# A change to a kernel

A Trainium2 kernel in Tile. Each change is traced through the code before it is run; then its result is given, and at the end why.

## The inputs

From the reference program:

~~~python
D_MODEL = 1024
BATCH = 1
SEQ = 1024
DEPTH = 1
N_META = 16
SSM_WIDTH = D_MODEL // 2
SSM_GROUP = 16
SSM_GROUPS = SSM_WIDTH // SSM_GROUP
SSM_STATE = 64
MLSTM_WIDTH = D_MODEL // 2
MLSTM_HEADS = 4
MLSTM_HEAD_DIM = MLSTM_WIDTH // MLSTM_HEADS
MLSTM_CHUNK = 64
QK_CONV = 4
FFN_DIM = 2816
FFN_CONV = 3
NORM_EPS = 1e-6
PAD_LOG_INPUT_GATE = -1e4
IN_WIDTHS = (SSM_WIDTH, MLSTM_WIDTH, MLSTM_WIDTH, MLSTM_WIDTH, MLSTM_WIDTH, MLSTM_HEADS, MLSTM_HEADS, D_MODEL, D_MODEL)
IN_SPLITS = tuple(int(s) for s in np.cumsum(IN_WIDTHS)[:-1])
N_IN = int(sum(IN_WIDTHS))
HEAD_DIM = 64
D_MIX = D_MODEL
RWKV_WIDTH = D_MIX // 2
ATTN_WIDTH = D_MIX - RWKV_WIDTH
RWKV_HEADS = RWKV_WIDTH // HEAD_DIM
ATTN_HEADS = ATTN_WIDTH // HEAD_DIM
W_LORA = max(32, int(round(1.8 * RWKV_WIDTH ** 0.5 / 32)) * 32)
A_LORA = max(32, int(round(1.8 * RWKV_WIDTH ** 0.5 / 32)) * 32)
G_LORA = max(32, int(round(0.6 * RWKV_WIDTH ** 0.8 / 32)) * 32)
ATTN_COLS = 3 * ATTN_WIDTH
def setup_inputs(seed=0):
    out = dict(first_inputs(seed))
    for name, value in second_inputs(seed + 1).items():
        if name != "x":
            out[name + "_2"] = value
    return out
def setup_inputs(seed=0):
    import zlib
    import numpy as np
    out = dict(_drawn_inputs(seed))
    spreads = {}
    factors = {}
    for name, (base, spread) in spreads.items():
        noise = np.random.default_rng([zlib.crc32(name.encode()), seed]).standard_normal(out[name].shape)
        drawn = base * np.exp(spread * noise) if base else spread * noise
        out[name] = jnp.asarray(drawn.astype(out[name].dtype))
    for name, factor in factors.items():
        out[name] = (out[name] * factor).astype(out[name].dtype)
    return out
~~~

## The kernel

This version passes the check below. Parts that the changes do not touch are left out, as marked.

~~~python
import math
from contextlib import ExitStack, contextmanager
import concourse.bass as bass
import concourse.tile as tile
from concourse import mybir
from concourse._compat import with_exitstack
F32 = mybir.dt.float32
F32R = mybir.dt.float32r
I32 = mybir.dt.int32
AF = mybir.ActivationFunctionType
ALU = mybir.AluOpType
AX = mybir.AxisListType
PSUM = bass.MemoryType.PSUM
DRAM = bass.MemoryType.DRAM
P = 128
D = 1024
KD = 8
NM = 16
T1 = 1040
T2 = 1024
NCK = 130
FF = 2816
NF = 22
EPS = 1e-6
MAGIC = 12582912.0
TWO_PI = 6.283185307179586
P1 = 6.28125
P2 = TWO_PI - P1
NEG = -1.0e30
NT = 256
# ... lines 31 to 37 stand in the diff
HF = 514
CHF = [(12, 268), (268, 526), (526, 782), (782, 1040)]
CH2 = [(0, 512), (512, 1024)]
TOK = [(0, 16)] + [(16 + 128 * i, 144 + 128 * i) for i in range(8)]
FFN_TAGS = dict(XE=3, WC=1, WU=2, RW=2, SH=6, SL=6, SS=2)
class Build:
    def __init__(self, ctx, tc, I, out, dbg=None):
        self.tc, self.nc, self.I, self.out, self.dbg = tc, tc.nc, I, out, dbg or {}
        self.const = ctx.enter_context(tc.tile_pool(name="const", bufs=1))
        self.glob = ctx.enter_context(tc.tile_pool(name="glob", bufs=1))
        self.tags = {"XHa": (self.glob, 4), "XHb": (self.glob, 4), "XLa": (self.glob, 4), "XLb": (self.glob, 4), "R": (self.glob, 1), "T": (self.glob, 3)}
        self.wp = ctx.enter_context(tc.tile_pool(name="wp", bufs=2))
        for t in ("wraw", "whi", "wlo"):
            self.tags[t] = (self.wp, 2)
        self.dr = ctx.enter_context(tc.tile_pool(name="dr", bufs=1, space=DRAM))
        self.n, self.sm, self.nsq, self.rdg = 0, None, 2, "T"
        self.turn = {"XH": 1, "XL": 1}
    def nm(self, s):
        self.n += 1
        return f"{s}_{self.n}"
    @contextmanager
    def region(self, name, **tags):
        pool = lambda n, b: self.tc.tile_pool(name=n, bufs=b, reuse_waits="tile")
        with pool(name, 1) as p, pool(name + "s", 2) as q, pool(name + "c", 1) as c:
# ... lines 62 to 64 left out
            yield
            self.tags, self.sm, self.const = old
    @contextmanager
    def then(self, outer, first, tags, second):
        with self.region(outer, Y=8), ExitStack() as a, ExitStack() as b:
# ... lines 70 to 74 left out
            yield leave
    def psum(self, ctx):
        self.pp = ctx.enter_context(self.tc.tile_pool(name="ps", bufs=1, space=PSUM))
        self.use, self.nq, self.nmm = {}, 0, 0
        self.big = [f"m{i}" for i in range(NMM)]
    def bank(self, shape, use):
        if use == "m":
            self.nmm += 1
            use = self.big[self.nmm % len(self.big)]
        return self.pp.tile(shape, F32, tag=self.use.get(use, use), name=self.nm("p" + use), bufs=1)
    def slot(self, shape, dtype=F32, name="s", tag="S"):
        if tag in self.turn:
            self.turn[tag] ^= 1
            tag += "ab"[self.turn[tag]]
        pool, n = self.tags[tag]
        return pool.tile(shape, dtype, tag=tag, name=self.nm(name), bufs=n)
    def pack(self, sizes, name="pk", tag="S"):
        t = self.slot([P, SLOT], name=name, tag=tag)
        res, o = [], 0
        for n in sizes:
            res.append(t[:, o:o + n])
# ... lines 96 to 101 left out
    def small(self, shape, dtype=F32, tag="t", bufs=None):
        return self.sm.tile(shape, dtype, tag=tag, name=self.nm(tag), bufs=bufs)
    def mm_ps(self, shape):
        return self.bank(shape, "m")
    def q_ps(self, shape):
        self.nq += 1
        if self.use:
            return self.bank(shape, f"q{self.nq % 2}")
        return self.bank(shape, f"x{self.nq % (8 - NMM)}")
# ... lines 111 to 117 left out
    def dma(self, out, in_):
        self.nc.sync.dma_start(out=out, in_=in_)
    def store(self, out, in_):
        self.nc.scalar.dma_start(out=out, in_=in_)
    def tt(self, o, a, b, op, eng=None):
        (eng or self.nc.vector).tensor_tensor(out=o, in0=a, in1=b, op=op)
    def ts(self, o, a, s1, op0, s2=None, op1=None, eng=None):
        kw = {} if op1 is None else {"op1": op1}
        (eng or self.nc.vector).tensor_scalar(out=o, in0=a, scalar1=s1, scalar2=s2, op0=op0, **kw)
    def stt(self, o, a, s, b, op0, op1):
        self.nc.vector.scalar_tensor_tensor(out=o, in0=a, scalar=s, in1=b, op0=op0, op1=op1)
    def act(self, o, a, f, **kw):
        self.nc.scalar.activation(o, a, f, **kw)
    def split(self, src, shape, name="hl", hi_eng="act", tag=("XH", "XL")):
        hi = self.slot(shape, F32R, name + "h", tag[0])
        lo = self.slot(shape, F32R, name + "l", tag[1])
        self.split_to(hi, lo, src, hi_eng)
        return hi, lo
    def split_to(self, hi, lo, src, hi_eng="act", lo_eng=None):
        if hi_eng == "act":
            self.nc.scalar.copy(hi, src)
        else:
            self.ts(hi, src, 1.0, ALU.mult, eng=self.nc.gpsimd)
        self.tt(lo, src, hi.bitcast(F32), ALU.subtract, eng=lo_eng)
    def weights(self, segs, gain=None):
        kt = max(k + s.shape[0] // P for s, k, _ in segs)
        m = max(c + s.shape[1] for s, _, c in segs)
        raw = self.wp.tile([P, kt, m], F32, tag="wraw", name=self.nm("wraw"))
# ... lines 146 to 153 left out
    def wcol(self, src, c0, m, gain=None):
# ... lines 155 to 157 left out
        nc.tensor.matmul(ps, a[0], b[0], start=start, stop=False, **kw)
        nc.tensor.matmul(ps, a[0], b[1], start=False, stop=False, **kw)
        nc.tensor.matmul(ps, a[1], b[0], start=False, stop=stop, **kw)
    def proj(self, w, rhs, chunks, sink, m0=0, m=P):
# ... lines 162 to 202 left out
    def params(self, specs):
        nc = self.nc
        res, group, rows = {}, [], 0
        def flush():
            nonlocal group, rows
            if not group:
                return
            st = self.wp.tile([P, P], F32, tag="wraw", name=self.nm("pst"))
            if rows < P:
                nc.gpsimd.memset(st, 0.0)
            r = 0
            for _, src, n in group:
                self.dma(out=st[r:r + n, :], in_=src)
                r += n
            ps = self.q_ps([P, P])
            nc.tensor.transpose(ps, st, self.ident)
            t = self.cst([P, rows], name="par")
            nc.vector.tensor_copy(t, ps[:, :rows])
            r = 0
            for name, _, n in group:
                res[name] = t[:, r:r + n]
                r += n
            group, rows = [], 0
# ... lines 226 to 244 left out
    def rstd(self, ps, w, n, out=None):
        nc = self.nc
        nb, bw = self.blocks(w)
# ... lines 248 to 259 left out
    def square_acc(self, acc, src, j, a, b, scale=1.0):
        if j == 0:
            self.act(acc[:, a:b], src, AF.Square, scale=scale)
        else:
            sq = self.small([P, 512], tag="sq", bufs=self.nsq)[:, :b - a]
            self.act(sq, src, AF.Square, scale=scale)
            self.tt(acc[:, a:b], acc[:, a:b], sq, ALU.add, eng=self.nc.gpsimd)
    def square_sum(self, ps, src, start, stop, scale=1.0):
        n = src.shape[1]
        sq = self.small([P, 264], tag="sqs", bufs=3)[:, :n] if n <= 264 else self.small([P, 512], tag="sq", bufs=self.nsq)[:, :n]
        self.act(sq, src, AF.Square, scale=scale)
        self.add_sums(ps, sq, start, stop)
    def rstd_chunk(self, out, acc, a, b, n):
        ps = self.sums_ps()
        self.add_sums(ps, acc[:, a:b], True, True)
        self.rstd(ps, b - a, n, out[:, a:b])
    def load_x(self):
# ... lines 277 to 286 left out
        for g in range(3):
            toks = TOK[3 * g:3 * g + 3]
            g0, g1 = toks[0][0], toks[-1][1]
            for k in range(KD):
# ... lines 291 to 299 left out
                else:
                    sq = self.small([P, 512], tag="sq", bufs=self.nsq)[:, :g1 - g0]
# ... lines 302 to 339 left out
        self.tt(a, ib, rhi.unsqueeze(2).to_broadcast(sh), ALU.mult, eng=g)
        self.tt(b, ib, rlo.unsqueeze(2).to_broadcast(sh), ALU.mult, eng=g)
        self.tt(t, a, b, ALU.add, eng=g)
# ... lines 343 to 346 left out
        self.tt(a, a, b, ALU.add, eng=g)
        self.ts(a, a, 3.1415925, ALU.min, -3.1415925, ALU.max, eng=g)
        self.act(sin, a, AF.Sin, scale=sgn[:, 0:1])
        self.stt(a, a, -1.0, a, ALU.mult, ALU.max)
        self.act(cos, a, AF.Sin, scale=-1.0, bias=self.hpi[:, 0:1])
    def ssm_params(self):
        nc, I, g = self.nc, self.I, self.nc.gpsimd
# ... lines 354 to 358 left out
        st = self.slot([32, 2, 2, 64], name="lst", tag="T")
# ... lines 360 to 362 left out
        ps = self.q_ps([P, 2, G])
# ... lines 364 to 369 left out
        self.dma(out=dt, in_=I["ssm_log_dt"].to_broadcast([P, G]))
# ... lines 371 to 377 left out
        ais, ain, _ = (v9(t) for t in pk[1])
# ... lines 379 to 425 left out
        self.tt(self.bb, b1, zrb, ALU.mult, eng=g)
        self.tt(bt, b2, zib, ALU.mult, eng=g)
        self.tt(self.bb, self.bb, bt, ALU.add, eng=g)
        self.tt(self.bb2, b2, zrb, ALU.mult, eng=g)
        self.tt(bt, b1, zib, ALU.mult, eng=g)
        self.tt(self.bb2, self.bb2, bt, ALU.subtract, eng=g)
# ... lines 432 to 436 left out
        self.c1, self.c2 = (g16(t) for t in self.pack([512, 512], "c12", "Y"))
# ... lines 438 to 455 left out
    def ssm_tables(self, j):
        nc, g = self.nc, self.nc.gpsimd
        gs = slice(8 * j, 8 * j + 8)
# ... lines 459 to 478 left out
        ks = t.rearrange("p a b c -> p a (b c)")[:16]
# ... lines 480 to 508 left out
        self.dma(out=du, in_=us)
# ... lines 510 to 528 left out
        self.tt(sw, sw, sin, ALU.mult, eng=g)
        self.tt(z, z, sw, ALU.add, eng=g)
# ... lines 531 to 536 left out
        self.tt(sw, sw, sin, ALU.mult, eng=g)
# ... lines 538 to 548 left out
        self.dma(out=dy, in_=sw)
# ... lines 550 to 566 left out
        self.dma(out=dst[:, F0:], in_=t[:, F0:])
# ... lines 568 to 577 left out
    def rsqrt_small(self, y, x, t):
        self.ts(y.bitcast(I32), x.bitcast(I32), -0.5, ALU.mult, 1597463007.0, ALU.add)
        for _ in range(3):
            self.tt(t, y, y, ALU.mult)
            self.stt(t, t, -0.5, x, ALU.mult, ALU.mult)
            self.stt(y, t, 1.5, y, ALU.add, ALU.mult)
# ... lines 584 to 587 left out
        ps = self.q_ps([P, 9, 2])
# ... lines 589 to 619 left out
    def gate_math(self):
# ... lines 621 to 627 left out
        self.dma(out=bg, in_=self.I["b_gates"].to_broadcast([P, 8]))
# ... lines 629 to 646 left out
        ps = self.q_ps([P, 2, n])
# ... lines 648 to 652 left out
        pt = self.q_ps([n, P])
# ... lines 654 to 670 left out
        pb = self.q_ps([P, 2, n])
# ... lines 672 to 681 left out
        self.dma(out=dm.rearrange("n h t -> (n h) t"), in_=mr)
# ... lines 683 to 688 left out
        self.act(floor, floor, AF.Exp, scale=-1.0)
# ... lines 690 to 706 left out
        self.act(th, c, AF.Tanh, scale=0.5 / s)
        self.stt(c, th, 1.0, c, ALU.add, ALU.mult)
        self.dma(out=dst, in_=c)
    def mlstm_head(self, h):
        nc, g = self.nc, self.g
        qT, kT = (self.slot([P, T1], name="qk", tag="U") for _ in range(2))
        self.dma(out=qT, in_=self.dq[0, h])
        self.dma(out=kT, in_=self.dq[1, h])
        mb = self.slot([P, T1], name="mb", tag="T")
        self.dma(out=mb[:, :16], in_=g["dm"][0:1, h, 0:16].to_broadcast([P, 16]))
        self.dma(out=mb[:, 16:].rearrange("p (n t) -> p n t", t=P),
                 in_=g["dm"][1:, h, :].unsqueeze(0).to_broadcast([P, 8, P]))
        pT = self.slot([P, T1], name="pT")
# ... lines 720 to 726 left out
        self.tt(qs, qs, qT, ALU.mult, eng=nc.gpsimd)
# ... lines 728 to 745 left out
        ss, r, f, t0 = (self.small([P, 9], tag=t) for t in ("ss", "rr", "ff", "t0"))
# ... lines 747 to 749 left out
        for i, (a, b) in enumerate(TOK):
# ... lines 751 to 756 left out
            sq = self.small([P, 512], tag="sq", bufs=self.nsq)
# ... lines 758 to 779 left out
        to = self.slot([P, T1], name="to", tag="T")
        self.dma(out=to[:, F0:], in_=self.dq[2, h][:, F0:])
# ... lines 782 to 834 left out
    def rows(self, weights, rhs, ch, acc, sink, scale, apart, between={}):
# ... lines 836 to 859 left out
    def mix_out(self, mg, leave):
# ... lines 861 to 878 left out
        def update(a, b, rp, xrs, tag):
            tot = self.sums_ps()
            for j0, xr in zip((0, 4), xrs):
                sq = self.slot([P, 4, 258], name="sq4", tag=tag)[:, :, :b - a]
# ... lines 883 to 893 left out
        def step(i):
            update(*CHF[i], rp[i], residual(*CHF[i], "U", "U"), "T")
            fx.early(CHF[i][0] - F0, CHF[i][1] - F0)
        late = []
# ... lines 898 to 909 left out
    def unit(self, fx, src, c0, dst, fine=False):
        nc, n, pool = self.nc, fx.n, self.nc.gpsimd
        r1 = self.wp.tile([P, 4, 2 * P], F32, tag="wraw", name=self.nm("wra"))
# ... lines 913 to 922 left out
        def piece(a, eng=None):
# ... lines 924 to 927 left out
        self.tt(s1, a21, a22, ALU.add, eng=pool)
        self.tt(s2, s1, a11, ALU.subtract, eng=pool)
        w["s2"] = piece(s2)
        w["s1"] = piece(s1)
        self.tt(a21, a11, a21, ALU.subtract, eng=pool)
        w["s3"] = piece(a21)
        self.tt(a12, a12, s2, ALU.subtract, eng=pool)
        w["s4"] = piece(a12)
        w["a22"] = piece(a22, pool)
        ch = [(0, 256), (256, n)] if fine or n > 512 else [(0, n)]
        acc = {}
        def prod(bank, wn, xn, start=False, stop=True):
# ... lines 940 to 971 left out
        self.nb = 0
# ... lines 973 to 994 left out
    def down(self, hid, w_down, y, last, each=None, after=None, between=None):
        nc = self.nc
        def load(f):
            g = self.slot([P, T2], name="hid", tag="T")
            self.dma(out=g, in_=hid[f])
            gh, gl, wh, wl = (self.slot(s, F32R, "dn", t) for s in ([P, T2], [P, KD, P]) for t in ("XH", "XL"))
            nc.scalar.copy(gh, g)
            self.tt(gl, g, gh.bitcast(F32), ALU.subtract, eng=nc.gpsimd)
            raw = self.wp.tile([P, KD, P], F32, tag="wraw", name=self.nm("wd")) if f % 2 else self.slot([P, KD, P], name="wd", tag="RW")
            self.dma(out=raw, in_=w_down[f * P:f * P + P, :].rearrange("f (k m) -> f k m", m=P))
            self.split_to(wh, wl, raw)
            return (gh, gl), (wh, wl)
# ... lines 1007 to 1025 left out
        nc, I, par = self.nc, self.I, self.par
# ... lines 1027 to 1030 left out
        self.dx2 = self.dram([KD, P, T2], "dx2")
# ... lines 1032 to 1077 left out
        self.dma(out=self.mixl, in_=self.I["rwkv_shift_mix_2"][:, 1664:1696].rearrange("o p -> p o"))
# ... lines 1079 to 1092 left out
    def lora_weights(self):
# ... lines 1094 to 1097 left out
        for i, nme in enumerate(("w_lora_up_2", "a_lora_up_2")):
            raw = self.slot([96, 512], name="lr", tag="V")
# ... lines 1100 to 1104 left out
    def out_gate(self):
        nc = self.nc
        self.dbon = self.dram([4, P, 2, T2], "dbon")
        raw = self.slot([96, 512], name="lr", tag="V")
        self.dma(out=raw, in_=self.I["g_lora_up_2"][0])
        lg = self.slot([96, 2, 512], F32R, "lg", "J")
        self.split_to(lg[:, 0], lg[:, 1], raw)
        for a, b in CH2:
            raw = self.slot([96, 512], name="gr", tag="V")
# ... lines 1114 to 1138 left out
        self.dma(out=self.dlora[:P], in_=l1)
        l2 = self.shifted(1664, 32, self.mixl[:, 0:1])
        self.act(l2, l2, AF.Tanh, scale=0.5)
        self.dma(out=self.dlora[P:], in_=l2)
    def lora_part(self, part):
        nc = self.nc
        raw = self.slot([64, NT], name="lrw", tag="V")
        self.dma(out=raw, in_=self.dlora[:64, NT * part:NT * part + NT])
# ... lines 1147 to 1175 left out
    def removal(self, j, k):
        nc = self.nc
        kk, sq, rn = (self.slot([P, T2], name="rm", tag="A") for _ in range(3))
# ... lines 1179 to 1185 left out
        self.act(sq, sq, AF.Exp, scale=-0.5)
        self.stt(rn, rn, -0.5, sq, ALU.mult, ALU.mult)
        self.tt(rn, rn, sq, ALU.mult, eng=nc.gpsimd)
        self.stt(rn, rn, 1.5, sq, ALU.add, ALU.mult)
        self.tt(kk, kk, rn, ALU.mult)
        self.dma(out=self.drkv[3, j], in_=kk)
    def rwkv_unit(self, u, sl):
# ... lines 1193 to 1195 left out
        ch = lambda t: t.rearrange("p q (c t) -> p q c t", t=32)
        V, tw, cs, sq, rn, ta, kk = (self.slot([P, 2, NT], name="pr", tag="V") for _ in range(7))
# ... lines 1198 to 1214 left out
        self.act(tw, cs, AF.Exp, scale=rate)
        self.act(cs, cs, AF.Exp, scale=-rate)
# ... lines 1217 to 1224 left out
        ps = self.q_ps([P, 2, NT])
        nc.tensor.matmul(ps, self.blk, rn, start=True, stop=True)
        self.tt(sq, ps, V, ALU.mult)
        self.dma(out=self.dbon[2 * g:2 * g + 2, :, 0, t0:t0 + NT].rearrange("q p t -> p q t"), in_=sq)
# ... lines 1229 to 1235 left out
        for e in range(2):
            r = slice(64 * e, 64 * e + 64)
            ps = self.q_ps([P, 4, 3, 32])
            for k in range(2):
                for q in range(2):
                    for c in range(4):
                        o = ps[32 * c:32 * c + 32, 2 * k + q]
                        t = slice(128 * k + 32 * c, 128 * k + 32 * c + 32)
                        at = dict(start=True, stop=True, tile_position=(64 * e, 32 * c))
# ... lines 1245 to 1252 left out
        for X, o in ((kk, LR.rearrange("p k h i c -> p (k h) i c")[:, :, 0, :64]), (ta, LR.rearrange("p k h i c -> p (k h) i c")[:, :, 1, :64]), (K, KT)):
# ... lines 1254 to 1275 left out
    def rwkv_maps(self, unit):
# ... lines 1277 to 1280 left out
        for k in range(2):
# ... lines 1282 to 1284 left out
            nc.scalar.copy(LR[:, k, :, 0], ps)
        maps = []
        for k in range(2):
            A = self.slot([96, 4, 4, 96], name="A", tag="A")
            by = lambda t: t.rearrange("p c (q e) t -> p e q c t", e=2)
            nc.scalar.copy(A.rearrange("p c h t -> p (c h) t")[:64, :, :64], self.ident[:64, :64].unsqueeze(1).to_broadcast([64, 16, 64]))
            for c in range(4):
                self.dma(out=A[64:, c, :, :64], in_=KT[32 * c:32 * c + 32, 4 * k:4 * k + 4])
            for e in range(2):
                r = slice(64 * e, 64 * e + 64)
                ps = self.map_ps([P, 2, 4, 32])
                for q in range(2):
                    nc.scalar.copy(by(A)[:64, e, q, :, 64:], R[r, q, 128 * k:128 * k + 128].rearrange("p (c t) -> p c t", t=32))
                    for c in range(4):
                        t = slice(128 * k + 32 * c, 128 * k + 32 * c + 32)
# ... lines 1300 to 1302 left out
            for c in range(4):
                r = slice(32 * c, 32 * c + 32)
# ... lines 1305 to 1308 left out
            yield A, wd
    def map_ps(self, shape):
        self.nmp += 1
        return self.bank(shape, ("c1", "m2")[self.nmp % 2])
    def rwkv_state(self, g, c):
        st = self.rstate.setdefault(g, {})
        if c not in st and c < T2 // 32:
            st[c] = self.small([96, 4, 64], tag=f"ST{g}", bufs=3)
            self.dma(out=st[c][64:96], in_=self.dvn[32 * c:32 * c + 32, 2 * g:2 * g + 2, :].rearrange(
                "t q (e v) -> t (q e) v", e=2))
            if c == 0:
                self.nc.gpsimd.memset(st[c][:64], 0.0)
        return st.get(c)
    def rwkv_chain(self, u, k, A, wd):
        nc = self.nc
        part, g = u // 2, u % 2
        yv = self.small([P, 2, P], tag="yv", bufs=2)
        with self.tc.high_priority():
            for c in range(4):
# ... lines 1328 to 1332 left out
                nxt = self.rwkv_state(g, cg + 1)
# ... lines 1334 to 1336 left out
                if nxt is not None:
                    self.tt(nxt[:64].rearrange("p (q e) v -> p q e v", q=2), ps[:64].rearrange("p (q e) v -> p q e v", q=2),
                            wd[:, :, cc].unsqueeze(3).to_broadcast([64, 2, 2, 64]), ALU.mult)
                nc.scalar.copy(yv[32 * c:32 * c + 32], ps[64:].rearrange("p (q e) v -> p q (e v)", q=2))
                self.rstate[g].pop(cg)
        t0 = NT * part + 128 * k
        self.dma(out=self.dyn[t0:t0 + P, 2 * g:2 * g + 2, :], in_=yv)
# ... lines 1344 to 1346 left out
    def rwkv(self):
        self.xt = self.small([P, 8, P], tag="xt", bufs=1)
        self.nc.gpsimd.memset(self.xt, 0.0)
        self.cp = self.bank([96, 2, 4, 64], "c0")
        prev, chains = None, []
        for u in range(NU + 1):
# ... lines 1353 to 1359 left out
            if prev:
                for k, m in enumerate(self.rwkv_maps(prev)):
                    chains.append((u - 1, k) + m)
                    if len(chains) > 2:
                        self.rwkv_chain(*chains.pop(0))
# ... lines 1365 to 1367 left out
    def rwkv_out(self, g, part):
        nc, par, pool = self.nc, self.par, self.nc.gpsimd
        t0 = NT * part
        nb = NT // P
        n = 4 * nb
        yn = self.slot([P, nb, 2, P], name="yn", tag="V")
        self.dma(out=yn, in_=self.dyn[t0:t0 + NT, 2 * g:2 * g + 2, :].rearrange("(t p) q v -> p t q v", p=P))
        y = yn.rearrange("p t q (e v) -> p (t q e) v", v=64)
        s, m, r, t = (self.small([P, n], tag=f"gn{i}", bufs=1) for i in range(4))
        nc.vector.tensor_reduce(out=s, in_=y, axis=AX.X, op=ALU.add)
        self.ts(m, s, 1.0 / 64.0, ALU.mult)
        self.tt(y, y, m.unsqueeze(2).to_broadcast([P, n, 64]), ALU.subtract)
        sq = self.slot([P, n, 64], name="sq", tag="V")
        self.act(sq, y, AF.Square)
        nc.vector.tensor_reduce(out=s, in_=sq, axis=AX.X, op=ALU.add)
        self.ts(m, s, 1.0 / 64.0, ALU.mult, 64e-5, ALU.add)
        self.rsqrt_small(r, m, t)
        self.tt(y, y, r.unsqueeze(2).to_broadcast([P, n, 64]), ALU.mult, eng=pool)
        for q in range(2):
            j = 2 * g + q
# ... lines 1388 to 1394 stand in the diff
            self.stt(b, ps.rearrange("p i t -> p (i t)"), par["ln_x_w"][:, j:j + 1], b, ALU.mult, ALU.add)
            self.stt(b, b, par["ln_x_b"][:, j:j + 1], bon[:, 1], ALU.add, ALU.mult)
            h, l = self.yr[j]
# ... lines 1398 to 1416 stand in the diff
            for j in range(4):
                w = self.wcol(self.I["w_in_2"][0], 1696 + 512 * i + j * P, P)
                t = self.slot([P, T2], name="at", tag="T")
                self.proj(w, self.x, CH2, lambda ci, a, b, ps: self.tt(t[:, a:b], ps, self.rs[:, a:b], ALU.mult))
                self.dma(out=self.dqkv[i, j], in_=t)
            if i < 2:
                self.rotary(i)
    def rotary_tables(self):
        nc, pool = self.nc, self.nc.gpsimd
        ii = self.small([P, 4], I32, tag="ii", bufs=1)
        ff = self.small([P, 5], tag="ff", bufs=1)
        pool.iota(ii[:, 0:1], pattern=[[0, 1]], base=0, channel_multiplier=1)
        for i, m in enumerate((7, 8, 112)):
# ... lines 1430 to 1435 left out
        fh = self.small([P, 1], F32R, tag="fh", bufs=1)
        nc.vector.tensor_copy(fh, ff[:, 3:4])
        self.tt(ff[:, 4:5], ff[:, 3:4], fh.bitcast(F32), ALU.subtract)
        w = self.slot([P, 5, P], name="rw", tag="A")
        it = w[:, 0].bitcast(I32)
# ... lines 1441 to 1444 left out
        t = self.small([P, 2, P], tag="rot", bufs=1)
# ... lines 1446 to 1448 left out
    def rotary(self, i):
        rows = self.dqkv[i].rearrange("j (h d) (b t) -> b d (j h) t", h=2, t=P)
        a, b = (self.slot([P, 8, P], name="ro", tag="T") for _ in range(2))
# ... lines 1452 to 1456 left out
        self.tt(b, b, self.sin.to_broadcast([P, 8, P]), ALU.mult, eng=self.nc.gpsimd)
# ... lines 1458 to 1460 left out
    def attn_mask(self):
        self.maskT = self.distance_mask([[1, T2]], 0, -1)
        self.mask = self.slot([P, T2], name="mask", tag="L")
        for h in range(2):
            ps = self.q_ps([P, 4, P])
            for i in range(4):
                d = 7 - 4 * h - i
                self.nc.tensor.transpose(ps[:, i], self.maskT[:, d * P:d * P + P], self.ident)
            self.nc.scalar.copy(self.mask[:, 512 * h:512 * h + 512], ps.rearrange("p i t -> p (i t)"))
    def distance_mask(self, pattern, base, cm):
# ... lines 1471 to 1473 left out
        di, bi = new("di", I32, "J"), new("bi", I32, "T")
# ... lines 1475 to 1491 left out
        return m
    def attn_tiles(self):
        pool = self.nc.gpsimd
        self.kl, self.qm = ([self.slot([P, T2], F32R, n, t) for t in ("XHa", "XHa", "A")] for n in ("kl", "qm"))
        self.vx = [self.slot([P, 8, 2, 65], name="vx", tag="XLa") for _ in range(2)]
        for kl in self.kl:
            self.ts(kl[64:66], self.ones[64:66, 0:1].to_broadcast([2, T2]), 1.0, ALU.mult, eng=pool)
# ... lines 1499 to 1521 stand in the diff
            nch = 1 if w <= 512 else 2
            for n in range(nch):
                a, b = n * (w // nch), (n + 1) * (w // nch)
                bb = max(b, 256)
                ps = self.mm_ps([P, bb - a])
# ... lines 1527 to 1625 stand in the diff
        for j in range(4):
            raw = self.slot([P, T2], name="yr", tag="YR")
            self.dma(out=raw, in_=self.dy[j])
            ys.append(self.split(raw, [P, T2], "ys", tag=("V", "XL")))
        acc = self.slot([P, T2], name="acc", tag="R")
        self.dx3 = self.dram([KD, P, T2], "dx3")
        x = []
        for j in range(KD):
            x.append(self.slot([P, T2], name="xr", tag="Y"))
            self.dma(out=x[j], in_=self.dx2[j])
        weights = lambda j: self.wcol(self.I["w_out_2"][0][4 * P:], j * P, P)
        def sink(j, a, b, ps):
            t = x[j][:, a:b]
            self.tt(t, t, ps, ALU.add)
            self.store(out=self.dx3[j, :, a:b], in_=t)
            return t
        most = lambda ch, *a: self.rows(weights, ys, ch, acc, sink, 1.0, *a)
        fx = Halves(self, x, n, self.par["ffn_norm_gain"])
        ch = [(a, a + 256) for a in range(0, T2, 256)]
        rs = most(ch[:2], False)
        def step(i):
            fx.scale(*ch[i], rs[i])
            fx.early(*ch[i])
        rs += most(ch[2:], True, {1: lambda: step(0), 3: lambda: step(1)})
        leave()
        for i in (2, 3):
            fx.scale(*ch[i], rs[i])
            fx.front(ch[i][0] - n, ch[i][1] - n)
        fx.back()
        return fx
    def ffn2(self, fx):
        nc, I, par = self.nc, self.I, self.par
        w = I["w_ffn_up_2"][0]
        hid = self.hidden(fx, w[:, :FF], w[:, FF:], par["ffn_conv_w"], par["ffn_conv_b"], AF.Silu)
        y = [self.slot([P, T2], name="y", tag="Y") for _ in range(KD)]
        g = self.slot([P, D], name="g", tag="WC")
        self.dma(out=g, in_=I["final_norm_gain_2"].unsqueeze(0).to_broadcast([P, D]))
# ... lines 1663 to 1668 left out
        def after(a, b):
            for i in range(a // P, b // P):
                o = self.slot([P, D], name="o", tag="XE")
                ss, m, r, t = (self.small([P, 2], tag=f"fn{i}", bufs=2) for i in range(4))
                pss = []
                for h in range(2):
                    ps = self.q_ps([P, 4, P])
                    for k in range(4):
                        nc.tensor.transpose(ps[:, k, :], y[4 * h + k][:, i * P:i * P + P], self.ident)
                    pss.append(ps.rearrange("p k d -> p (k d)"))
                    self.act(o[:, 512 * h:512 * h + 512], pss[h], AF.Square, accum_out=ss[:, h:h + 1])
                m, r, t = m[:, :1], r[:, :1], t[:, :1]
                self.tt(m, ss[:, :1], ss[:, 1:], ALU.add)
                self.ts(m, m, 1.0 / D, ALU.mult, EPS, ALU.add)
                self.rsqrt_small(r, m, t)
                for h in range(2):
                    c = slice(512 * h, 512 * h + 512)
# ... lines 1686 to 1688 left out
class Halves:
    def __init__(self, B, x, n, gain):
        self.B, self.x, self.n, self.gain, self.op, self.tmp = B, x, n, gain, {}, None
    def scale(self, a, b, rs):
        for k in range(KD):
            t = self.x[k][:, a:b]
            self.B.stt(t, t, self.gain[:, k:k + 1], rs, ALU.mult, ALU.mult)
    def put(self, name, k, tag, src, a, b, eng=None):
        op = self.op.setdefault(name, [])
        if k == len(op):
            t = self.B.slot([P, 2, self.n], F32R, name, tag)
            op.append((t[:, 0], t[:, 1]))
        self.B.split_to(op[k][0][:, a:b], op[k][1][:, a:b], src, lo_eng=eng)
    def early(self, a, b):
        for i, (name, tag) in enumerate((("x11", "XH"), ("x21", "XL"))):
            for k in range(4):
                self.put(name, k, tag, self.x[2 * k + i][:, a:b], a, b, self.B.nc.gpsimd)
    def front(self, a, b):
        B, n, pool = self.B, self.n, self.B.nc.gpsimd
        if self.tmp is None:
            self.tmp = B.slot([P, 2, 2, 258], name="t12", tag="WC")
            u, v = (B.slot([P, 2, n], name="t34", tag="WU") for _ in range(2))
# ... lines 1711 to 1713 left out
        for k in range(4):
            x11, x12, x21, x22 = (self.x[2 * k + i][:, h * n + a:h * n + b] for i in range(2) for h in range(2))
            t1, t2 = (self.tmp[:, k % 2, i, :b - a] for i in range(2))
            B.tt(t1, x12, x11, ALU.subtract)
            B.tt(t2, x22, t1, ALU.subtract)
            self.put("t2", k, "XH", t2, a, b)
            self.put("t1", k, "XL", t1, a, b)
            B.tt(self.t3[k][:, a:b], x22, x12, ALU.subtract, eng=pool)
            B.tt(self.t4[k][:, a:b], x21, t2, ALU.subtract, eng=pool)
# ... lines 1723 to 1728 left out
def block1(B, leave):
    B.load_x()
    B.x = list(zip(B.xh, B.xl))
# ... lines 1732 to 1743 left out
def block2(B):
    B.rstate = {}
    B.nsq = 2
    B.dy = B.dram([4, P, T2], "dy2")
    with B.region("b2m", A=3, J=2, B=2, K=6, L=3, V=7, U=1):
        B.use = {t: f"x{i}" for i, t in enumerate(("q0", "q1", "a", "c0", "c1"))}
        B.big, B.nmp = ["m0", "m1"], 0
# ... lines 1751 to 1754 left out
        B.attn_mask()
        B.out_gate()
        B.rkv(0)
        B.rwkv()
        B.attn_in()
        B.attn_tiles()
        B.yr = [tuple(B.slot([P, T2], F32R, "yr", t) for t in ("XHb", "XLb")) for _ in range(4)]
        for part in range(T2 // NT):
# ... lines 1763 to 1769 stand in the diff
def emit(tc, I, out, dbg=None):
    with ExitStack() as ctx:
        B = Build(ctx, tc, I, out, dbg)
        B.constants()
        B.psum(ctx)
        B.par = B.params([
            ("g_mix_pre", I["g_mix_pre"][0].rearrange("(k p) -> k p", p=P), 8),
            ("g_mix_post", I["g_mix_post"][0].rearrange("(k p) -> k p", p=P), 8),
# ... lines 1778 to 1800 left out
        with B.then("y1", "b1", dict(S=10, U=2), "f1") as leave:
# ... lines 1802 to 1823 left out
~~~

## The check

Each version is built for the chip and then run in the instruction-level simulator with its race detector on. The run must end, and the outputs must be finite and agree with the reference within bounds. A version can fail by a data race, a semaphore race, a deadlock, NaN or inf, wrong values, a read of memory that it has not written, or a refusal by the build. The simulator fills memory that was never written with NaN and refuses most reads of bytes that still belong to an earlier tile. Tile gives a tile its slot at its first write; tiles of one tag take their slots in the order in which the code first writes them, while other ready work may be reordered; a deadlock over slots is found when the kernel is built. The race detector takes semaphore waits and drains, with what follows from them, as order. Queue order serves between TensorE's matmuls and transposes, except in the row-tile case below; on another engine it does not order a compute instruction's write after an earlier compute instruction's read, whatever the distance. It also counts as data races, when nothing orders them, two engines on one PSUM bank and 32-partition quadrant, reads included; two matmuls from different row tiles of one tiling mode into one bank and quadrant; and two Pool instructions in which different Q7 cores both read or both write the same 16 partitions, the cores being counted from each operand's start partition. A wait on an engine's compute instruction covers its earlier compute instructions. Most reads of SBUF or PSUM bytes last written under another tensor's name are refused, padding included.

## Change 1, to the kernel above

~~~diff
--- before.py
+++ after.py
@@ -31,7 +31,7 @@
 NC = NT // 32
 NU = 2 * T2 // NT
 SLOT = 1056
-FREE = 1
+FILL = 30
 NMM = 3
 CH1 = [(0, 352), (352, 696), (696, 1040)]
 F0 = 12
@@ -1388,7 +1388,7 @@
             bon = self.slot([P, 2, NT], name="bon", tag="V")
             nc.vector.tensor_copy(bon[:, 0, :1], yn[:, 0, q, :1])
             self.dma(out=bon, in_=self.dbon[j, :, :, t0:t0 + NT])
-            ps = self.q_ps([P, nb, P])
+            ps = self.bank([P, nb, P], "q1")
             for i in range(nb):
                 nc.tensor.transpose(ps[:, i, :], yn[:, i, q], self.ident)
             b = bon[:, 0]
@@ -1398,19 +1398,30 @@
             self.split_to(h[:, t0:t0 + NT], l[:, t0:t0 + NT], b, lo_eng=pool)
             self.dump("yr", b, lambda o: o[j][:, t0:t0 + NT])
     def mix_rwkv(self):
-        w = self.I["w_out_2"][0][:4 * P]
+        wo = self.I["w_out_2"][0][:4 * P]
+        def load(j):
+            raw, h, l = (self.slot([P, 4, P], dt, "wo", "V") for dt in (F32, F32R, F32R))
+            self.dma(out=raw, in_=wo[:, j * P:j * P + P].rearrange("(k p) m -> p k m", p=P))
+            return raw, h, l
+        nxt = load(0)
+        yield
+        self.split_to(nxt[1], nxt[2], nxt[0])
+        yield
         for j in range(KD):
-            raw, h, l = (self.slot([P, 4, P], dt, "wo", "V") for dt in (F32, F32R, F32R))
-            self.dma(out=raw, in_=w[:, j * P:j * P + P].rearrange("(k p) m -> p k m", p=P))
-            self.split_to(h, l, raw)
+            (_, h, l), nxt = nxt, load(j + 1) if j + 1 < KD else None
             for a, b in CH2:
                 x = self.slot([P, 512], name="xo", tag="K")
                 self.dma(out=x, in_=self.dx2[j, :, a:b])
                 ps = self.bank([P, 512], "q1")
                 for k, (yh, yl) in enumerate(self.yr):
                     self.mm3(ps, (h[:, k], l[:, k]), (yh[:, a:b], yl[:, a:b]), k == 0, k == 3)
-                self.tt(x, x, ps, ALU.add)
-                self.store(out=self.dx2[j, :, a:b], in_=x)
+                    def later(x=x, ps=ps, j=j, a=a, b=b):
+                        self.tt(x, x, ps, ALU.add)
+                        self.store(out=self.dx2[j, :, a:b], in_=x)
+                    if k == 1 and a and nxt:
+                        yield lambda w=nxt: self.split_to(w[1], w[2], w[0])
+                    else:
+                        yield later if k == 3 else None
     def attn_in(self):
         self.dqkv = self.dram([3, 4, P, T2], "dqkv")
         for i in range(3):
@@ -1499,23 +1510,28 @@
         for vx in self.vx:
             pool.memset(vx[:, :, :, 64:], 1.0)
         self.dmx = self.dram([8, 2, 8, P], "dmx")
-    def attn_max(self, j, e, hd):
+    def attn_heads(self, h):
         nc, pool = self.nc, self.nc.gpsimd
-        h = 2 * j + e
-        r = slice(64 * e, 64 * e + 64)
+        j, r = h // 2, slice(64 * (h % 2), 64 * (h % 2) + 64)
         kl, qm = self.kl[h % 3], self.qm[h % 3]
         qq, kk = (self.slot([P, T2], F32R, n, t) for n, t in (("qq", "A" if h % 3 > 1 else "whi"), ("kk", "J" if h % 3 > 1 else "wlo")))
-        hd[h] = qq, kk
-        for i, t in ((0, qq), (1, kk)):
-            raw = self.slot([P, T2], name="raw", tag="wraw")
+        self.hd[h] = qq, kk
+        raws = [self.slot([P, T2], name="raw", tag="wraw") for _ in range(2)]
+        for i, raw in enumerate(raws):
             for o in (0, 64):
                 self.dma(out=raw[o:o + 64], in_=self.dqkv[i, j][r])
-            nc.scalar.copy(t, raw)
-            if i == 0:
-                nc.scalar.copy(qm[:64], raw[:64])
-                self.tt(qq[64:], raw[64:], qq[64:].bitcast(F32), ALU.subtract, eng=pool)
-            else:
-                self.tt(kl[:64], raw[:64], kk[:64].bitcast(F32), ALU.subtract, eng=pool)
+        yield
+        nc.scalar.copy(qq, raws[0])
+        self.tt(qq[64:], raws[0][64:], qq[64:].bitcast(F32), ALU.subtract, eng=pool)
+        yield
+        nc.scalar.copy(kk, raws[1])
+        self.tt(kl[:64], raws[1][:64], kk[:64].bitcast(F32), ALU.subtract, eng=pool)
+        yield
+        nc.scalar.copy(qm[:64], raws[0][:64])
+        yield
+    def attn_max(self, h):
+        nc = self.nc
+        kl, qm, (qq, kk) = self.kl[h % 3], self.qm[h % 3], self.hd[h]
         mx = self.small([P, 9], tag="mx", bufs=2)
         for i in range(8):
             w = (i + 1) * P
@@ -1527,99 +1543,162 @@
                 qs = slice(i * P, i * P + P)
                 nc.tensor.matmul(ps, qq[:, qs], kk[:, a:bb], start=True, stop=False)
                 nc.tensor.matmul(ps, qm[:64, qs], kl[:64, a:bb], start=False, stop=True)
-                nc.vector.tensor_tensor_reduce(
+                yield lambda ps=ps, i=i, n=n, nch=nch, a=a, b=b: nc.vector.tensor_tensor_reduce(
                     out=ps[:, :b - a], in0=ps[:, :b - a], in1=self.mask[:, (7 - i) * P + a:(7 - i) * P + b], scale=1.0,
                     scalar=mx[:, 8:9] if n else -3.0e38, op0=ALU.add, op1=ALU.max,
                     accum_out=mx[:, i:i + 1] if n == nch - 1 else mx[:, 8:9])
-                yield
         pt = self.mm_ps([8, P])
         nc.tensor.transpose(pt, mx[:, :8], self.ident)
-        mh = self.small([8, 2, P], F32R, tag="mh", bufs=1)
-        self.act(mh[:, 0], pt, AF.Copy, scale=-1.0)
-        self.stt(mh[:, 1], pt, -1.0, mh[:, 0].bitcast(F32), ALU.mult, ALU.subtract)
-        self.dma(out=self.dmx[h].rearrange("r i t -> i r t"), in_=mh.bitcast(F32))
-        self.dma(out=qm[64:66].bitcast(F32), in_=self.dmx[h].rearrange("r i t -> r (i t)"))
+        def later():
+            mh = self.small([8, 2, P], F32R, tag="mh", bufs=1)
+            self.act(mh[:, 0], pt, AF.Copy, scale=-1.0)
+            self.stt(mh[:, 1], pt, -1.0, mh[:, 0].bitcast(F32), ALU.mult, ALU.subtract)
+            self.dma(out=self.dmx[h].rearrange("r i t -> i r t"), in_=mh.bitcast(F32))
+            self.dma(out=qm[64:66].bitcast(F32), in_=self.dmx[h].rearrange("r i t -> r (i t)"))
+        yield later
     def attn_values(self, j):
-        vT = self.slot([P, T2], name="vT", tag="wraw")
+        vT = self.slot([P, T2], name="vT", tag="U")
         self.dma(out=vT, in_=self.dqkv[2, j])
+        yield
+        yield
         for h in range(2):
             ps = self.bank([P, 4, P], "q0")
             for i in range(4):
                 b = 4 * h + i
                 self.nc.tensor.transpose(ps[:, i, :], vT[:, b * P:b * P + P], self.ident)
-            self.nc.scalar.copy(self.vx[j % 2][:, 4 * h:4 * h + 4, :, :64], ps.rearrange("p i (e v) -> p i e v", e=2))
-    def attn_sum(self, j, e, hd):
+            yield lambda: self.nc.scalar.copy(self.vx[j % 2][:, 4 * h:4 * h + 4, :, :64], ps.rearrange("p i (e v) -> p i e v", e=2))
+    def attn_norm(self, j, on, st):
         nc, pool = self.nc, self.nc.gpsimd
-        kl, qm, vx = self.kl[(2 * j + e) % 3], self.qm[(2 * j + e) % 3], self.vx[j % 2]
-        qq, kk = hd.pop(2 * j + e)
-        if e == 0:
-            self.attn_values(j)
-            self.on = self.slot([P, 8, 2, 64], name="on", tag="XLa"), self.small([P, 2, 8, 2], tag="as", bufs=2)
-        on, st = self.on
-        for ch in range(2):
-            po = self.bank([P, 4, 65], ("a", "c0")[ch])
-            b = 512 * ch + 512
-            last = b // P - 1
-            for k in range(last + 1):
-                a = max(512 * ch, k * P)
-                aa = min(a, b - 256)
-                ps = self.mm_ps([P, b - aa])
-                ks = slice(k * P, k * P + P)
-                nc.tensor.matmul(ps, kk[:, ks], qq[:, aa:b], start=True, stop=False)
-                nc.tensor.matmul(ps, kl[:66, ks], qm[:66, aa:b], start=False, stop=True)
-                if k % 2 == 0:
-                    pT2 = self.slot([P, T2], name="pT", tag="T")
-                pT = pT2[:, 512 * (k % 2):512 * (k % 2) + b - a]
-                self.tt(pT, ps[:, a - aa:], self.maskT[:, a - k * P:b - k * P], ALU.add)
-                self.act(pT, pT, AF.Exp, scale=0.125)
-                for i in range(a // P, b // P):
-                    nc.tensor.matmul(po[:, i - 4 * ch], pT[:, i * P - a:i * P - a + P], vx[:, k, e],
-                                     start=k == 0 and i == 4 * ch, stop=k == last)
-                if k < last:
-                    yield
-            bs = slice(4 * ch, 4 * ch + 4)
-            nc.scalar.copy(on[:, bs, e], po[:, :, :64])
-            nc.scalar.copy(st[:, 0, bs, e:e + 1], po[:, :, 64:])
-            yield
-        if e == 0:
-            return
         ss, den = st[:, 1], st[:, 0]
+        yield
         sq = self.slot([P, 8, 2, 64], name="sqa", tag="R")
         self.act(sq, on, AF.Square)
-        nc.vector.tensor_reduce(out=ss, in_=sq, axis=AX.X, op=ALU.add)
-        f, t = (self.small([P, 8, 2], tag=n, bufs=2) for n in ("af", "at"))
         self.tt(den, den, den, ALU.mult)
         self.ts(den, den, 64.0 * EPS, ALU.mult)
+        yield
+        yield lambda: nc.vector.tensor_reduce(out=ss, in_=sq, axis=AX.X, op=ALU.add)
+        f, t = (self.small([P, 8, 2], tag=n, bufs=2) for n in ("af", "at"))
         self.tt(ss, ss, den, ALU.add)
         self.ts(ss, ss, 1.0 / 64.0, ALU.mult)
-        self.rsqrt_small(f, ss, t)
+        yield
+        self.ts(f.bitcast(I32), ss.bitcast(I32), -0.5, ALU.mult, 1597463007.0, ALU.add)
+        for _ in range(3):
+            self.tt(t, f, f, ALU.mult)
+            self.stt(t, t, -0.5, ss, ALU.mult, ALU.mult)
+            yield
+            self.stt(f, t, 1.5, f, ALU.add, ALU.mult)
         self.tt(on, on, f.unsqueeze(3).to_broadcast([P, 8, 2, 64]), ALU.mult, eng=pool)
+        yield
+        yield
         y = self.slot([P, T2], name="yat", tag="R")
         g = self.par["attn_norm_gain"][:, j:j + 1]
         for ch in range(2):
             pb = self.bank([P, 4, P], "q0")
             for i in range(4):
                 nc.tensor.transpose(pb[:, i], on[:, 4 * ch + i].rearrange("p e v -> p (e v)"), self.ident)
-            self.act(y[:, 512 * ch:512 * ch + 512], pb.rearrange("p i t -> p (i t)"), AF.Copy, scale=g)
+            yield lambda: self.act(y[:, 512 * ch:512 * ch + 512], pb.rearrange("p i t -> p (i t)"), AF.Copy, scale=g)
         self.dump("yattn", y, lambda o: o[j])
         self.dma(out=self.dy[j], in_=y)
     def attn(self):
-        hd = {}
-        heads = [(j, e) for j in range(4) for e in range(2)]
-        for h in heads[:2]:
-            for _ in self.attn_max(*h, hd):
-                pass
-        for i, h in enumerate(heads):
-            if i == FREE:
-                self.big = ["m0", "m1", "m2", "c1"]
-            mx = self.attn_max(*heads[i + 2], hd) if i + 2 < len(heads) else None
-            for n, _ in enumerate(self.attn_sum(*h, hd)):
-                for _ in range(2 if n % 2 else 1):
-                    if mx:
-                        next(mx, None)
-            if mx:
-                for _ in mx:
-                    pass
+        nc = self.nc
+        self.hd, self.big = {}, ["m0", "m1"]
+        pieces = [(h, ch, k) for h in range(8) for ch in range(2) for k in range(4 * ch + 4)]
+        late, side = [], []
+        def span(ch, k):
+            a, b = max(512 * ch, k * P), 512 * ch + 512
+            return a, min(a, b - 256), b
+        def score(p):
+            h, ch, k = pieces[p]
+            kl, qm, (qq, kk) = self.kl[h % 3], self.qm[h % 3], self.hd[h]
+            a, aa, b = span(ch, k)
+            ps = self.bank([P, b - aa], ("m2", "c1")[p % 2])
+            ks = slice(k * P, k * P + P)
+            nc.tensor.matmul(ps, kk[:, ks], qq[:, aa:b], start=True, stop=False)
+            nc.tensor.matmul(ps, kl[:66, ks], qm[:66, aa:b], start=False, stop=True)
+            return ps
+        def masked(p, ps):
+            h, ch, k = pieces[p]
+            a, aa, b = span(ch, k)
+            if k % 2 == 0:
+                self.pT2 = self.slot([P, T2], name="pT", tag="T")
+            pT = self.pT2[:, 512 * (k % 2):512 * (k % 2) + b - a]
+            self.tt(pT, ps[:, a - aa:], self.maskT[:, a - k * P:b - k * P], ALU.add)
+            return pT
+        def gather(p, pT):
+            h, ch, k = pieces[p]
+            j, e = h // 2, h % 2
+            a, _, b = span(ch, k)
+            if k == 0:
+                self.po = self.bank([P, 4, 65], ("a", "c0")[ch])
+            if (ch, k, e) == (0, 0, 0):
+                self.on = self.slot([P, 8, 2, 64], name="on", tag="XLa"), self.small([P, 2, 8, 2], tag="as", bufs=2)
+            last = b // P - 1
+            for i in range(a // P, b // P):
+                nc.tensor.matmul(self.po[:, i - 4 * ch], pT[:, i * P - a:i * P - a + P], self.vx[j % 2][:, k, e],
+                                 start=k == 0 and i == 4 * ch, stop=k == last)
+            if k == last:
+                po, (on, st) = self.po, self.on
+                bs = slice(4 * ch, 4 * ch + 4)
+                def later():
+                    nc.scalar.copy(on[:, bs, e], po[:, :, :64])
+                    nc.scalar.copy(st[:, 0, bs, e:e + 1], po[:, :, 64:])
+                late.append(later)
+                if ch and e:
+                    side.append(self.attn_norm(j, on, st))
+        def step(g):
+            f = next(g, False)
+            if f:
+                late.append(f)
+            return f is not False
+        def flush():
+            while late:
+                late.pop(0)()
+        def run(*gs):
+            gs = list(gs)
+            while gs:
+                gs = [g for g in gs if step(g)]
+                flush()
+        fill = self.mix_rwkv()
+        with self.tc.manual_schedule(engines={mybir.EngineType.PE, mybir.EngineType.DVE, mybir.EngineType.Activation}):
+            for h in range(2):
+                run(self.attn_heads(h))
+                run(self.attn_max(h))
+            run(self.attn_values(0))
+            ps, w, pT = score(0), None, None
+            heads = mx = None
+            for p in range(len(pieces) + 1):
+                h, s = p // 12, p % 12
+                live = p < len(pieces)
+                if s == 0 and mx:
+                    run(mx)
+                if s == 0 and h < 6:
+                    heads, mx = self.attn_heads(h + 2), None
+                if s == 4:
+                    mx = None
+                    if h < 6:
+                        run(heads)
+                        mx = self.attn_max(h + 2)
+                    if h % 2 and h < 7:
+                        side.append(self.attn_values(h // 2 + 1))
+                was, ps = ps, score(p + 1) if p + 1 < len(pieces) else None
+                w = masked(p, was) if live else None
+                if s < 4 and h < 6:
+                    step(heads)
+                for _ in range(2 - s % 2 if mx else 0):
+                    step(mx)
+                if live:
+                    self.act(w, w, AF.Exp, scale=0.125)
+                if pT is not None:
+                    gather(p - 1, pT)
+                pT = w
+                if side and not step(side[0]):
+                    side.pop(0)
+                if p >= FILL:
+                    step(fill)
+                flush()
+            run(fill)
+            for g in side:
+                run(g)
     def mix_out2(self, leave):
         nc, n = self.nc, T2 // 2
         ys = []
@@ -1763,7 +1842,6 @@
             for g in range(2):
                 B.rwkv_out(g, part)
         B.attn()
-        B.mix_rwkv()
     B.use, B.big = {}, [f"m{i}" for i in range(NMM)]
     with B.then("y2", "m2", dict(V=4, YR=4), "f2") as leave:
         B.ffn2(B.mix_out2(leave))
~~~

### Trace

1. The hunks in order.
 - `FREE` goes and `FILL = 30` comes.
 - `rwkv_out` takes its transpose bank by name, `"q1"` (tag x1).
 - `mix_rwkv` becomes a generator: tag V (7 slots), tag K (6), bank x1, DRAM `dx2`.
 - `attn_max` is split. `attn_heads` loads `qq`, `kk`, `kl`, `qm` through wraw/whi/wlo/A/J. `attn_max` keeps banks m0/m1 and small tiles `mx`, `mh`.
 - `attn_values` puts `vT` in tag U and uses bank q0.
 - `attn_sum` becomes `score` (m2/c1), `masked` (tag T), `gather` (banks a/c0) and `attn_norm` (R, q0).
 - `attn` runs under `manual_schedule` for PE, DVE and Activation.
 - `block2` drops its `B.mix_rwkv()` call.

2. Banks. `B.use` maps q0,q1,a,c0,c1 to x0..x4, and m0,m1,m2 map to themselves, which gives 8 tags and 8 banks of 2 KiB. The largest tile, `[P,512]` F32, is 2048 bytes per partition. `po` `[P,4,65]` is 1040 bytes. All fit.

3. Does a delayed closure leave a bank needed too early? `score(p+1)` uses `("m2","c1")[(p+1)%2]`. Its previous tile is piece p-1, read by `masked(p-1)` one trip earlier. At p=0, piece 0 is in m2 and `score(1)` takes c1. At p=1, `score(2)` takes m2 after `masked(0)`. At p=95 there is no further score and `masked(95)` reads c1. With three engines held in written order, no later reader precedes the writer it needs.

4. `attn_max` can be stepped twice before `flush()`. Does the final transpose read `mx[:, :8]` before the last reduce is written? Yields: i=0..3 give 4 and i=4..7 give two each, so 12; the `pt` step is the 13th. Steps per head from `range(2 - s % 2)`, s=4..11: 2,1,2,1,2,1,2,1 = 12. All 12 reduces are flushed by s=11. The 13th comes from `run(mx)` at the next s==0, after that flush. Column 7 is thus written before `transpose(pt, mx[:, :8], ...)`. For heads 0 and 1, `run` flushes after every step.

5. Pairs of max steps need two banks before a flush. `self.big` has two, and `nmm` alternates. The trip at s=4 fills one each of m0 and m1, both reduces are flushed, then s=5 takes one. The `mx[:, 8:9]` carry goes from the n=0 reduce to the n=1 reduce; `late` is first in, first out, so it keeps that order.

6. Closure variables. The reduce lambda binds ps, i, n, nch, a and b as defaults. In `mix_rwkv`, `later` binds x, ps, j, a, b, and the split binds `w=nxt`. The lambdas in `attn_values` and `attn_norm` capture h/ps and ch/pb late, but each is flushed before that generator advances again. No stale index arises.

7. Operand rotation. Head h+2 writes `kl[(h+2)%3]` and `qm`, those of head h-1. The last score of head h-1 is issued at p=12h-2, and the new copies start at p=12h+1. Tag whi serves heads 0,1,3,4,6,7 over two slots: head 4 loads from p=24, and head 1's last score is at p=22; head 7 loads from p=60, and head 4's last is at p=58. Tag A: `kl[2]` and `qm[2]` hold two of three slots, `qq` of heads 2 and 5 the third; head 2's last score is at p=34 and head 5 starts at p=36. Tag J follows the same times.

8. Bytes of the operands. `qq` is copied whole and then its rows 64: become the low part. `kk` is whole. `kl[:64]` is raw minus kk. `qm[:64]` is copied in the fourth step, before `attn_max` exists. `qm[64:66]` is filled by DMA from `dmx[h]` in the closure of step 13, at p=12(h+1) for head h+2, while that head's first score is issued at p=12(h+2)-1. Rows 64:66 of `kl` were set in `attn_tiles`. Pool operands are all in SBUF; PSUM is read only by DVE and Activation.

9. Values. `attn_values(1)` is appended at p=16: DMA at 16, transposes and copies at 18 and 19. `gather` of head 2 begins at p=25. `attn_values(2)` runs at p=40..44, rewriting `vx[0]`; heads 0 and 1 finish reading it at p=24, and head 4's gather starts at p=49. `attn_values(3)` runs at 64..68 for p=73. `side` steps one generator at a time, so q0 has one user. `attn_norm(0)` starts at 24 and ends by 35, clear of 40.

10. Does the norm read `on` before its last copy? At p=24, `gather(23)` appends `later` and the generator; its first step only reaches the bare `yield`, and `flush()` then writes `on` and `st`. The Square is issued at p=25. `den` is squared and scaled, the reduce writes `ss` in the flush at p=26, and the sum follows. The inlined root has the same three rounds as `rsqrt_small`. At p=96, norm(3) takes that empty step, the flush runs, and `run(g)` completes it.

11. Probability tiles. `pT2` is taken at even k and `gather(p-1)` follows `masked(p)`, so at most two of the three T slots are live. The Exp on piece p-1 was issued in the previous trip, before its gather. `po` takes start only at k==0 and i==4*ch. By the Trainium skill's PSUM page, that clears the bank's bits and the other disjoint columns then overwrite; later k add. The copy out is flushed in the trip of the last k, and the next use of that bank is later.

12. Fill. It takes two steps, then 8 per j, 66 yields in all; p=30..96 gives 67 steps. For j=0, `load(1)` runs, h/l of 0 are used, and the split of 1 comes at the second chunk, k==1, before j=1's matmuls. At most h_j, l_j, raw_{j+1}, h_{j+1}, l_{j+1} are needed at once: five of seven V slots. First writes go raw, h, l for each j, as the slots are asked for. Bank x1 stays open over four steps with nobody else in it; the add is flushed before the next chunk's `start=True`. At j=7 `nxt` is None and k==1 yields None.

13. Could the in-order engines form a cycle with slots? Every wait checked in steps 3 to 12 points backward in the written order, the stores on the Activation queue included. `rwkv_out` and fill share V and x1, in code order. Tag U has one slot whose earlier holder is in omitted lines; the printed lines show no live holder during attention. The internals of `manual_schedule` are not printed either.

14. Weighing. The riskiest new access is the transpose of `mx[:, :8]` behind deferred reduces, closed by the twelve steps ending at s=11 and `run(mx)` at s==0. Next is the tag U reuse, which rests on omitted lines. No fault was found, so the forecast is that the version passes.

Verdict before the run: it passes the check (chance of passing: 80 in 100).

### Result

The version passed the check.

## Why change 1 passed

A near version read memory that it had not written, or went out of bounds:

~~~text
RuntimeError: Attempt to read data for sbuf tensor as_3217_22885 (id: 2115) accessed memory that's potentially conflicting with
  - idx_114_492 (line 101, 
~~~

From that version to this one:

~~~diff
--- before.py
+++ after.py
@@ -1571,4 +1571,5 @@
         nc, pool = self.nc, self.nc.gpsimd
         ss, den = st[:, 1], st[:, 0]
+        yield
         sq = self.slot([P, 8, 2, 64], name="sqa", tag="R")
         self.act(sq, on, AF.Square)
~~~

The riskiest point is the hand-over from `gather` to `attn_norm`. At k == last, `gather` puts the copies out of `po` into `late`; they write `on[:, bs, e]` and `st[:, 0, bs, e:e + 1]`. With `ch and e` set it also appends `attn_norm(j, on, st)` to `side`. In the same trip `step(side[0])` comes before `flush()`. The bare `yield` after `ss, den = st[:, 1], st[:, 0]` makes that first step empty, so the copies are emitted first. The Square on `on` and `self.tt(den, den, den, ALU.mult)` come a trip later, at p=25 for j=0.

The near version lacks exactly that `yield`. At p=24 its first step emits the Square and the multiply ahead of the last copies, so `den` for ch=1, e=1 is unwritten. The message names `as_3217_22885`, the tile of `tag="as"`, holding bytes of `idx_114_492`. The reading instruction is not named; it is likely the first `den` multiply.

The rule comes from the check's text and the message: most reads of bytes last written under another tensor's name are refused. The order of emission comes from the code. Dependencies follow that order, so no wait could repair a read emitted before its write.

On a chip. No chip run of this version is shown, and a pass in the simulator leaves that open.

The trace in hindsight. Step 10 decided it: it asked whether the norm reads before the last copy, and closed it with the bare `yield` and `flush()`, which is the very line the near version lacks. Recounted: 12 max yields against 2,1,2,1,2,1,2,1; norm(0) over p=24 to 35; 66 fill yields in 67 trips. Step 14 ranked the `mx` transpose as riskiest, though the `on`/`st` hand-over was at least as tight. Step 13 rested on omitted lines for tag U and on the unprinted `manual_schedule`; the pass settles both doubts for the build and simulator only.

To carry over. When a software pipeline defers writes in a list flushed at the end of a trip, check that a consumer generator queued in that same trip emits no read of those tiles before the flush.
